# A change to a kernel

A Trainium2 kernel in raw Bass. Each change is traced through the code before it is run; then its result is given, and at the end why.

## The inputs

From the reference program:

~~~python
D_MODEL = 1024
BATCH = 1
SEQ = 512
DEPTH = 1
GRID_W = 64
CTX_LEN = 256
D_FF = 2816
MACARON_WEIGHT = 0.5
S5_WIDTH = 512
S5_GROUP = 16
S5_GROUPS = S5_WIDTH // S5_GROUP
S5_STATE = 64
GLA_HEADS = 4
GLA_DK = 64
GLA_DV = 128
GLA_KEY = GLA_HEADS * GLA_DK
GLA_VAL = GLA_HEADS * GLA_DV
GLA_GATE_RANK = 16
GLA_GATE_NORM = 16.0
GLA_CHUNK = 64
N_DIR = 2
N_BRANCH = 2
N_MOD = 9
RMS_EPS = 1e-6
D_IN = S5_WIDTH + 2 * GLA_KEY + 2 * GLA_VAL + N_DIR * GLA_GATE_RANK + N_BRANCH * D_MODEL
kernel_name = 'hybrid_s5_gla_macaron_dit_layer'
f32 = jnp.float32
~~~

The reference program's inputs, by name, type and shape:

~~~text
x: float32 [1, 512, 1024]
c: float32 [1, 1024]
ctx: float32 [1, 256, 1024]
c_ctx: float32 [1024]
ada_w: float32 [1, 1024, 9216]
ada_b: float32 [1, 9216]
ffn1_norm: float32 [1, 1024]
ffn1_w_gate: float32 [1, 1024, 2816]
ffn1_w_up: float32 [1, 1024, 2816]
ffn1_w_down: float32 [1, 2816, 1024]
mix_norm: float32 [1, 1024]
w_in: float32 [1, 1024, 4128]
s5_lambda_re: float32 [1, 2, 32, 64]
s5_lambda_im: float32 [1, 2, 32, 64]
s5_log_dt: float32 [1, 2, 32]
s5_b_re: float32 [1, 2, 32, 64, 16]
s5_b_im: float32 [1, 2, 32, 64, 16]
s5_c_re: float32 [1, 2, 32, 16, 64]
s5_c_im: float32 [1, 2, 32, 16, 64]
s5_d: float32 [1, 512]
s5_glu_w: float32 [1, 512, 512]
s5_glu_b: float32 [1, 512]
s5_out: float32 [1, 512, 1024]
gla_gate_up: float32 [1, 2, 16, 256]
gla_gate_b: float32 [1, 2, 256]
gla_norm: float32 [1, 512]
gla_out: float32 [1, 512, 1024]
w_o: float32 [1, 1024, 1024]
ffn2_norm: float32 [1, 1024]
ffn2_w_gate: float32 [1, 1024, 2816]
ffn2_w_up: float32 [1, 1024, 2816]
ffn2_w_down: float32 [1, 2816, 1024]
final_norm: float32 [1024]
~~~

## The kernel

This version passes the check below. Parts that the changes do not touch are left out, as marked.

~~~python
from contextlib import ExitStack
import math
import numpy as np
import concourse.bass as bass
from concourse import mybir
F32 = mybir.dt.float32
F32R = mybir.dt.float32r
I32 = mybir.dt.int32
ALU = mybir.AluOpType
ACT = mybir.ActivationFunctionType
AX = mybir.AxisListType
P = 128
D = 1024
KD = D // P
FF = 2816
NL, NC = 512, 256
NT = NL + NC
# ... lines 18 to 22 left out
CH = 8
NCH = NT // CH
# ... lines 25 to 33 left out
SEG = 4
NSEG = FF // P // SEG
TAIL = FF // P - NSEG * SEG
# ... lines 37 to 39 left out
class Seg:
    def __init__(self, jobs, tiles, side):
        self.jobs, self.step = jobs, 2 if side else 1
        self.down0 = 2 * tiles * self.step
        self.count = self.down0 + KD
    def gu(self, v):
# ... lines 46 to 48 left out
    def down(self, k):
        return self.jobs + self.down0 + k
class Part:
    def __init__(self, reps, tiles, side, segs, units, jobs):
        self.reps, self.tiles, self.side, self.segs, self.units, self.jobs = reps, tiles, side, segs, units, jobs
        self.useg = 2 * tiles + 4
        self.jseg = Seg(0, tiles, side).count
def _parts(spec):
    parts, segs, units, jobs = [], 0, 0, 0
    for reps, tiles, side in spec:
        p = Part(reps, tiles, side, segs, units, jobs)
        parts.append(p)
        segs, units, jobs = segs + reps, units + reps * p.useg, jobs + reps * p.jseg
    return parts, jobs
BATCHES = G // 8
assert BATCHES == NSEG - 1
PARTS1, FFN1_JOBS = _parts([(1, SEG, False), (NSEG - 1, SEG, True), (1, TAIL, False)])
PARTS2, FFN2_JOBS = _parts([(NSEG, SEG, False), (1, TAIL, False)])
# ... lines 67 to 72 stand in the diff
    for name, count in parts:
        table[name] = n
        n += count
    table["end"] = n
_number(UNIT, [("ffn1", FFN_UNITS), ("u", 4), ("glr", 1), ("k", 2), ("q", 2), ("r", 4), ("v", 4), ("ga", 8),
               ("gb", 8), ("glu", 2), ("ma", 4), ("mb", 4), ("wo", 8), ("ffn2", FFN_UNITS)])
_number(JOB, [("vec", 1), ("x", KD), ("ada0", 1), ("lam", 1), ("norm0", 2), ("ada1", 1), ("ffn1", FFN1_JOBS), ("norm1", 2),
              ("u", CH), ("glr", 1), ("k", 2), ("q", 2), ("ada8", 1), ("chunks", 28), ("v", 4), ("vt", 6),
              ("ga", 8), ("gb", 8), ("z0", 1), ("y", 8), ("yt", 4), ("z1", 1), ("glu", 4), ("gla", 38), ("ybt", 4), ("mb", KD),
              ("wo", KD), ("norm2", 2), ("ffn2", FFN2_JOBS), ("norm3", 2), ("out", 4)])
NADA = 9 * KD
# ... lines 84 to 127 left out
def build(nc, a, out):
# ... lines 129 to 154 left out
    vt = place("vt", [P, P], F32)
    mod = place("mod", [P, NADA, 2], F32)
    amul = place("amul", [P, 3, KD, 2], F32)
# ... lines 158 to 172 left out
    act_hi = place("act_hi", [P, SEG, NT], F32R)
    act_lo = place("act_lo", [P, SEG, NT], F32R)
    silu = place("silu", [P, 2, NT], F32)
    gu = place("gu", [P, 2, NT], F32)
# ... lines 177 to 268 left out
    def lat(j):
        return ps[:, 2 * (j % 4), :]
    def ctx_(j):
        return ps[:, 2 * (j % 4) + 1, :]
    def both(j, n):
        return ps[:, 2 * (j % 4):2 * (j % 4) + 2, 0:n]
    def ada_cols(j, c0=0):
        return lat(j)[:, c0:c0 + 2 * KD].rearrange("p (t v) -> p t v", v=2)
    ADA_COL = 384
    with ExitStack() as es:
        def sem(name):
            return es.enter_context(nc.semaphore(name))
        job_done = sem("job_done")
        slot_read = [sem(f"slot_read{s}") for s in range(4)]
        w_here = [sem(f"w_here{s}") for s in range(4)]
        w_split = sem("w_split")
        hi_made = sem("hi_made")
        ada_here0 = [sem(f"ada_first{s}") for s in range(ADA_RING0)]
        ada_here = [sem(f"ada_here{s}") for s in range(ADA_RING)]
        ada_used = sem("ada_used")
        acc_ok = sem("acc_ok")
# ... lines 290 to 292 left out
        s5_in = sem("s5_in")
        s5_own = sem("s5_own")
        s5_in_used = sem("s5_in_used")
# ... lines 296 to 301 stand in the diff
        ssq_ok = sem("ssq_ok")
        rstd_ok = sem("rstd_ok")
        xn_ok = sem("xn_ok")
# ... lines 305 to 315 left out
        k_ok = sem("k_ok")
# ... lines 317 to 354 left out
        def is_done(eng, j):
            eng.wait_ge(job_done, j + 1)
# ... lines 357 to 359 left out
        def _(sp):
            def unit(n, src, view):
                s = n % 4 if isinstance(n, int) else None
                sp.wait_ge(w_split, n + 1)
                sp.dma_start(view, src).then_inc(w_here[s], 16)
            def raw(s, k, c):
                return w_raw[:, s, 0:k * c].rearrange("p (k c) -> p k c", k=k)
            def ada_src(g, k):
                return a["ada_w"][0][P * k:P * k + P, bass.ds(g * D, D)]
# ... lines 369 to 375 stand in the diff
            for t in range(2):
                sp.dma_start(x_in[:, 4 + t, :], a["ctx"][0, P * t:P * t + P, :]).then_inc(x_landed, 16)
            for k in range(KD):
                for g in (1, 0):
                    s = 2 * (k % (ADA_RING0 // 2)) + g
                    past = k - ADA_RING0 // 2
                    if past >= 0:
                        if g:
                            sp.wait_ge(acc_ok, 2 * past + 2)
                        else:
                            sp.wait_ge(ada_used, past + 1)
                    sp.dma_start(ada_w0[:, s, :], ada_src(g, k)).then_inc(ada_here0[s], 16)
            def s5_batch(i):
                sp.wait_ge(s5_in_used, i + 1)
                gs = bass.ds(i * 8, 8)
                for d in range(NDIR):
                    for q, name in enumerate(("s5_b_re", "s5_b_im")):
                        src = a[name][0, d, gs].rearrange("g p c -> p g c")
                        sp.dma_start(bm[64 * q:64 * q + 64, d, :, :], src).then_inc(s5_in, 16)
                        sp.dma_start(bms[64 - 64 * q:128 - 64 * q, d, :, :], src).then_inc(s5_in, 16)
                    for q, name in enumerate(("s5_c_re", "s5_c_im", "s5_c_re")):
                        sp.dma_start(c_in[:, d, q, :], a[name][0, d, gs].rearrange("g c p -> (g c) p"))\
                            .then_inc(s5_in, 16)
            def ffn(first, pre, parts, with_ada):
                wg, wu, wd = (a[f"{pre}_{w}"][0] for w in ("w_gate", "w_up", "w_down"))
                gu_src = [w.rearrange("(k p) c -> p k c", p=P) for w in (wg, wu)]
                wd_src = wd.rearrange("(k p) c -> p k c", p=P)
                def seg(part, i):
                    tiles = part.tiles
# ... lines 405 to 410 stand in the diff
                        s = (u0 + v) % 4
# ... lines 412 to 431 stand in the diff
                for q in range(4):
                    unit(n + q, w_in[:, 2 * q:2 * q + 2, c0:c0 + 512], raw((n + q) % 4, 2, 512))
            def tall(n, count, c0, c=P):
# ... lines 435 to 438 left out
            sp.wait_ge(xn_ok, 2 * KD)
            sp.dma_start(x_scr, x[:, :, 0:NL]).then_inc(x_spilled, 16)
# ... lines 441 to 447 left out
            sp.wait_ge(b_out, 16 + 16 * 4 * BATCHES)
            is_done(sp, JOB["ada8"])
            for b in range(8):
                if b >= 3:
                    sp.wait_ge(st_used, b - 2)
# ... lines 453 to 458 left out
            for q in range(2):
                sp.wait_ge(c_out[q], 16 + 32 * BATCHES)
            sp.wait_ge(k_out, 16 + 32 * BATCHES)
            for b in range(8):
                if b >= 3:
                    sp.wait_ge(st_used, 8 + b - 2)
# ... lines 465 to 467 left out
                for g in range(4):
                    lags = bass.AP(k_scr.tensor, (g0 + g) * 15 * GC, [[GC, CH], [G * 15 * GC, GC], [1, P]])
                    sp.dma_start(stream2[b % 3][:, 0, g, :], lags).then_inc(st_here[b % 3], 16)
# ... lines 471 to 477 left out
            for name, w in (("ma", "s5_out"), ("mb", "gla_out")):
                src = a[w][0].rearrange("(k p) c -> p k c", p=P)
# ... lines 480 to 483 left out
            for q in range(8):
                n = UNIT["wo"] + q
                if q == 4:
                    is_done(sp, JOB["mb"] + KD - 1)
                    sp.dma_start(x[:, :, 0:NL], x_scr).then_inc(x_back, 16)
                unit(n, w_o[:, :, P * q:P * q + P], raw(n % 4, KD, P))
            ffn(UNIT["ffn2"], "ffn2", PARTS2, False)
            for t in range(4):
                sp.wait_ge(outc_ok, t + 1)
                sp.dma_start(out[0, P * t:P * t + P, :], out_sb[:, t % 2, :]).then_inc(out_done[t % 2], 16)
            for s in range(2):
                sp.wait_ge(out_done[s], 32)
        @block.gpsimd
        def _(pool):
            pool.sem_inc(w_split, 4)
# ... lines 499 to 505 left out
            def parts(s, cols, made):
# ... lines 507 to 509 left out
                pool.tensor_tensor(w_lo[:, s, 0:cols], w_raw[:, s, 0:cols], w_hi[:, s, 0:cols].bitcast(F32),
                                   ALU.subtract).then_inc(w_split, 1)
# ... lines 512 to 515 left out
            def ffn(units, jobs, parts_, fresh):
                def seg(part, i):
                    js = Seg(jobs + part.jobs, part.tiles, part.side)
                    for v in range(part.useg):
                        n = units + part.units + v
                        pool.wait_ge(w_here[n % 4], i * (4 * part.useg) + 16 * (n // 4 + 1))
                        if not (fresh and n < 4):
                            user = js.gu(v - 4) if v >= 4 else js.jobs - KD + 2 * v + 1
                            pool.wait_ge(job_done, i * part.jseg + (user + 1))
# ... lines 525 to 535 stand in the diff
                split(n, 8 * 2 * RANK if n == UNIT["glr"] else 1024)
                if n == UNIT["u"] + 3:
                    pool.wait_ge(h_ok, 2 * KD)
                    pool.memset(zmask[:, :], 1.0).then_inc(pool_own, 1)
# ... lines 540 to 551 left out
        def _(pe):
            def split_mm(terms):
                last = None
                first = True
                for n, term in enumerate(terms):
                    if len(term) == 2:
                        pe.wait_ge(*term)
                        continue
                    sh, sl, moving = term
                    for q, (st, part) in enumerate(((sl, 0), (sh, 1), (sh, 0))):
                        for mv in moving:
                            last = pe.matmul(mv[2], st, mv[part], start=(first and q == 0),
                                             stop=(n == len(terms) - 1 and q == 2))
                    first = False
                return last
            def wv(s, k, c):
                return [w[:, s, 0:k * c].rearrange("p (k c) -> p k c", k=k) for w in (w_hi, w_lo)]
# ... lines 569 to 572 left out
            transpose(lat(JOB["vec"])[:, 0:P], vecs[:, :]).then_inc(job_done, 1)
            pe.wait_ge(x_landed, 16 * 6)
            for k in range(KD):
# ... lines 576 to 580 left out
                last.then_inc(job_done, 1)
# ... lines 582 to 584 left out
            for k in range(KD):
# ... lines 586 to 590 left out
                last.then_inc(ada_used if k < KD - 1 else job_done, 1)
# ... lines 592 to 596 left out
            transpose(lat(j)[:, DG:2 * DG], lam_in[:, 1, :]).then_inc(job_done, 1)
            def s5_side(i, v, j):
                h = v // 2
                pe.wait_ge(bp_ok, i * 8 + (v + 1))
                if v % 2 == 0:
                    if v == 0:
                        pe.wait_ge(s5_in, i * (16 * 14) + 16 * 14)
                        for d in range(NDIR):
                            for q in range(2):
                                c = (2 * d + q) * P
                                transpose(ctx_(j)[:, c:c + P],
# ... lines 608 to 610 left out
                else:
                    lag0 = h % 2
                    for g in range(4):
                        last = pe.matmul(lat(j)[0:GC, P * g:P * g + P], bb[:, h % 2, 4 * (h // 2) + g, :],
# ... lines 615 to 630 stand in the diff
                wait_read(pe, j)
                for t in range(n // P):
                    last = pe.matmul(lat(j)[:, t:t + 1], ssq[:, P * t:P * t + P], ones[:, 0:1], start=True, stop=True)
                last.then_inc(job_done, 1)
                wait_read(pe, j + 1)
                pe.wait_ge(rstd_ok, norm_count[0])
                for t in range(n // P):
                    o = lat(j + 1)[:, P * t:P * t + P] if t < 4 else ctx_(j + 1)[:, P * (t - 4):P * (t - 3)]
                    last = pe.matmul(o, rstd_w[:, t, :], ident[:, :], start=True, stop=True)
                last.then_inc(job_done, 1)
            norm_count = [0]
            def ffn(units, jobs, parts, n, norms, act_base):
                two = n == NT
                def seg(part, i):
                    tiles = part.tiles
                    u0 = units + part.units
                    un = i * part.useg + u0
                    js = Seg(jobs + part.jobs, tiles, part.side)
                    def slot_free(j):
                        pe.wait_ge(slot_read[j % 4], j // 4 + i * (part.jseg // 4))
                    for v in range(2 * tiles):
# ... lines 652 to 660 stand in the diff
                            if v == 0 and part.segs == 0:
                                terms.append((h_ok, KD * norms + k + 1))
                            if two:
                                mv = [(h_hi[:, k, 384 * q:384 * q + 384], h_lo[:, k, 384 * q:384 * q + 384],
                                       (lat, ctx_)[q](j)[:, 0:384]) for q in range(2)]
                            else:
                                mv = [(h_hi[:, k, 0:NL], h_lo[:, k, 0:NL], lat(j))]
                            terms.append((wh[:, k, :], wl[:, k, :], mv))
                        split_mm(terms).then_inc(job_done, 1)
# ... lines 670 to 697 stand in the diff
            norm_sum(JOB["norm1"], NT)
            def wide_jobs(n, j0, count, cols, rows):
                for t in range(count):
                    j = j0 + t
                    if t == 0:
                        pe.wait_ge(w_split, n + 8)
                    wait_read(pe, j)
                    terms = []
                    for k in range(KD):
# ... lines 707 to 709 left out
                        mv = [(w_hi[:, s, 512 * (k % 2):512 * (k % 2) + 512], w_lo[:, s, 512 * (k % 2):512 * (k % 2) + 512],
                               lat(j)[0:rows, :])]
                        terms.append((cols(h_hi, k, t), cols(h_lo, k, t), mv))
                    split_mm(terms).then_inc(job_done, 1)
            def tall_jobs(n, j0, count, toks, c=P):
                for t in range(count):
                    j = j0 + t
                    pe.wait_ge(w_split, n + t + 5)
                    wait_read(pe, j)
                    wh, wl = wv((n + t) % 4, KD, c)
                    terms = []
                    for k in range(KD):
                        mv = [(h_hi[:, k, 0:NL], h_lo[:, k, 0:NL], lat(j)[0:c, :])]
# ... lines 723 to 725 left out
                    split_mm(terms).then_inc(job_done, 1)
# ... lines 727 to 731 left out
            def turn_u(b, j):
# ... lines 733 to 739 left out
                last.then_inc(job_done, 1)
            def state_inputs(b, j):
# ... lines 742 to 752 left out
                last.then_inc(job_done, 1)
                if b % 2:
                    is_done(pe, j)
                    pe.sem_inc(st_used, 1)
# ... lines 757 to 764 left out
            for t in range(6):
# ... lines 766 to 772 left out
                last.then_inc(job_done, 1)
            tall_jobs(UNIT["ga"], JOB["ga"], 8, NL)
            tall_jobs(UNIT["gb"], JOB["gb"], 8, NL)
            def gate_logits(p):
# ... lines 777 to 782 left out
                last.then_inc(job_done, 1)
# ... lines 784 to 786 left out
            for b in range(8):
# ... lines 788 to 798 left out
                last.then_inc(job_done, 1)
                is_done(pe, j)
                pe.sem_inc(st_used, 1)
            for c in range(4):
# ... lines 803 to 809 left out
                last.then_inc(job_done, 1)
            gate_logits(1)
            pe.wait_ge(yl_ok, 4)
            for q in range(2):
                n = UNIT["glu"] + q
                pe.wait_ge(w_split, n + 5)
                wh, wl = wv(n % 4, 4, 256)
                for h in range(2):
                    j = JOB["glu"] + 2 * q + h
                    wait_read(pe, j)
                    split_mm([(wh[:, k, P * h:P * h + P], wl[:, k, P * h:P * h + P],
                               [(y_hi[:, k, :], y_lo[:, k, :], lat(j))]) for k in range(4)]).then_inc(job_done, 1)
            def out_product(name, t, j, yh, yl):
                n = UNIT[name] + t // 2
                pe.wait_ge(w_split, n + 5)
                wait_read(pe, j)
                wh, wl = wv(n % 4, 4, 256)
                c = slice(P * (t % 2), P * (t % 2) + P)
                terms = []
# ... lines 829 to 841 left out
            for p in range(4):
# ... lines 843 to 878 left out
                for t in range(4):
# ... lines 880 to 893 left out
                    last.then_inc(job_done, 1)
                ma_jobs("out", p)
            pe.wait_ge(ybtok_ok, 1)
            for c in range(4):
# ... lines 898 to 901 left out
                last.then_inc(job_done, 1)
            for t in range(KD):
                out_product("mb", t, JOB["mb"] + t, yb_hi, yb_lo)
            for q in range(KD):
                n, j = UNIT["wo"] + q, JOB["wo"] + q
                pe.wait_ge(w_split, n + 5)
                wait_read(pe, j)
                wh, wl = wv(n % 4, KD, P)
                terms = []
# ... lines 911 to 914 left out
                split_mm(terms).then_inc(job_done, 1)
# ... lines 916 to 919 left out
            for t in range(4):
# ... lines 921 to 925 left out
                last.then_inc(job_done, 1)
        @block.scalar
        def _(act):
# ... lines 929 to 936 left out
            for name, n in rows:
                src = a[name]
                while len(src.shape) > 1:
                    src = src.rearrange("a b -> (a b)") if len(src.shape) == 2 else src.rearrange("a b c -> (a b c)")
                act.dma_start(vecs[r0:r0 + n, :], src.rearrange("(r p) -> r p", p=P)).then_inc(vec_in, 16)
# ... lines 942 to 953 left out
            act.activation(vt[:, :], lat(j)[:, 0:P], ACT.Copy).then_inc(slot_read[j % 4], 1)
# ... lines 955 to 958 left out
            for k in range(KD):
# ... lines 960 to 962 left out
                act.activation(x[:, k, NL:NT], ctx_(j)[:, 0:NC], ACT.Copy).then_inc(slot_read[j % 4], 1)
# ... lines 964 to 984 left out
            def norm(q, j, n):
                for k in range(KD):
# ... lines 987 to 992 left out
                    act.activation(silu[:, k % 2, 0:n], x[:, k, 0:n], ACT.Square).then_inc(sq_ok, 1)
# ... lines 994 to 1000 left out
                act.wait_ge(cols_ok, q + 1)
                for k in range(KD):
                    act.wait_ge(xn_ok, KD * q + k + 1)
                    parts = [(slice(0, NL), 0)] + ([(slice(NL, NT), 1)] if n == NT else [])
                    for c, v in parts:
# ... lines 1006 to 1012 stand in the diff
                        jg, ju = js.gu(2 * f), js.gu(2 * f + 1)
                        dst, src = silu[:, f % 2, 0:n], lat(jg)
                        if n == NT:
                            dst, src = dst.rearrange("p (b c) -> p b c", b=2), both(jg, 384)
                        act.wait_ge(job_done, (jg + 1) + i * part.jseg)
                        act.activation(dst, src, ACT.Silu).then_inc(slot_read[jg % 4], 1)
                        if part.side:
                            j = js.side(2 * f)
# ... lines 1021 to 1028 stand in the diff
                        if n == NT and part.segs == 0 and f == 1:
                            s5_trig()
                        if part.side and f % 2:
                            act.wait_ge(k_ok, i * 2 + (f // 2 + 1))
# ... lines 1033 to 1045 stand in the diff
                j = JOB["u"] + s
                is_done(act, j)
                act.activation(u_tok[:, :, CH - 1 - s, :], lat(j)[0:NCH, :].rearrange("p (g c) -> p g c", c=GC), ACT.Copy)\
                    .then_inc(slot_read[j % 4], 1)
# ... lines 1050 to 1069 left out
            for name, b, j in CHUNK_JOBS:
                is_done(act, j)
                if name == "ut":
                    act.activation(ut[:, 4 * b:4 * b + 4, :], lat(j)[:, 0:4 * NCH].rearrange("p (g c) -> p g c", g=4),
                                   ACT.Copy).then_inc(slot_read[j % 4], 1)
                elif name == "r":
                    act.activation(r_sb[:, b, :], lat(j), ACT.Silu).then_inc(slot_read[j % 4], 1)
                else:
                    src = lat(j)[:, 0:4 * NCH].rearrange("p (g c) -> p c g", g=4)
# ... lines 1079 to 1083 left out
                    act.activation(xs[:, 0:nctx, dgs], ctxs, ACT.Copy).then_inc(slot_read[j % 4], 1)
            for q in range(4):
                evac_tokens(JOB["v"] + q, v_t[:, q, :], NT, P)
            for t in range(6):
                j = JOB["vt"] + t
                is_done(act, j)
                act.activation(v_sb[:, t, :], lat(j), ACT.Copy).then_inc(slot_read[j % 4], 1)
# ... lines 1091 to 1126 left out
            for c in range(4):
                j = JOB["yt"] + c
                is_done(act, j)
                src = lat(j).rearrange("p (t k) -> p t k", t=CH)
                act.activation(token_order(y32[:, c, :]), src, ACT.Copy)
                act.activation(token_order(y_hi[:, c, :]), src, ACT.Copy).then_inc(yh_ok, 1)
            softplus(1)
            for c in range(4):
# ... lines 1135 to 1141 left out
                if c == 3:
                    for e in range(4):
                        act.activation(ya_hi[:, e, :], y32[:, e, :], ACT.Copy).then_inc(glu_sig, 1)
            taken_ma = [0]
            def take_ma(name, p):
                for _ in range(MA_AFTER.get((name, p), 0)):
# ... lines 1148 to 1150 left out
                    act.activation(ma[:, t, :], lat(j), ACT.Copy).then_inc(slot_read[j % 4], 1)
                    taken_ma[0] += 1
            for p in range(4):
# ... lines 1154 to 1165 left out
                for t in range(4):
# ... lines 1167 to 1171 left out
                    act.sem_inc(o_ok, 1)
# ... lines 1173 to 1180 left out
            for c in range(4):
                j = JOB["ybt"] + c
                was_read(act, j)
                act.activation(yb_hi[:, c, :], r_sb[:, c, :], ACT.Copy).then_inc(ybh_ok, 1)
            for t in range(KD):
                act.wait_ge(m32_ok, t + 1)
                act.activation(m_hi[:, t, :], mt[:, t % 2, 2, :], ACT.Copy).then_inc(mh_ok, 1)
# ... lines 1188 to 1194 stand in the diff
                is_done(act, j)
                if t >= 2:
                    act.wait_ge(out_done[t % 2], 16)
                act.activation(out_sb[:, t % 2, :].rearrange("p (b c) -> p b c", b=2), both(j, 512), ACT.Copy)\
                    .then_inc(slot_read[j % 4], 1)
                was_read(act, j)
                act.sem_inc(outc_ok, 1)
        @block.vector
        def _(dve):
# ... lines 1204 to 1208 left out
            TT, TS, STT = dve.tensor_tensor, dve.tensor_scalar, dve.scalar_tensor_tensor
# ... lines 1210 to 1213 left out
            dve.sem_inc(s5_in_used, 1)
            dve.sem_inc(b_out, 16)
            dve.sem_inc(k_out, 16)
            for q in range(2):
                dve.sem_inc(c_out[q], 16)
# ... lines 1219 to 1292 left out
            def s5_b(i, h):
# ... lines 1294 to 1296 left out
                s5_link(i, dve.tensor_copy(pw[:, :, :, :],
                                           powers[:, :, :, bass.ds(i * 8 + (G * (h % 2) + 4 * (h // 2)), 4)]))
                TT(bp[:, :, :, :], half_power(0, CH, rev), half_matrix(bb, h, CH), ALU.mult)
                s5_link(i, TT(tmp, half_power(1, CH, rev), half_matrix(bbs, h, CH), ALU.mult))
                TT(bp[:, :, :, :], bp[:, :, :, :], tmp, ALU.add).then_inc(bp_ok, 1)
            def s5_c(i, h):
                dve.wait_ge(bp_ok, i * 8 + (2 * h + 1))
                dve.wait_ge(c_out[h % 2], i * 32 + (16 * (h // 2) + 16))
                o, rev = cp[:, h % 2, :, :, :], h % 2 == 1
                TT(o, half_power(0, 9, rev), half_matrix(cm, h, 9), ALU.mult)
                s5_link(i, TT(ptmp[:, :, :, :], half_power(1, 9, rev), half_matrix(cms, h, 9), ALU.mult))
                TT(o, o, ptmp[:, :, :, :], ALU.subtract).then_inc(bp_ok, 1)
            def s5_lags(i, h, j, read):
                src = lat(j)[0:GC, :].rearrange("p (g t c) -> p g t c", g=4, c=GC)
                if h % 2 == 0:
                    dve.wait_ge(k_out, i * 32 + (16 * (h // 2) + 16))
                    dve.tensor_copy(kf[:, :, 7:15, :], src).then_inc(slot_read[j % 4], 1)
                    read()
                    return
                dve.tensor_copy(kf[:, :, 0:7, :], src[:, :, 0:7, :])
                TT(kf[:, :, 7, :], src[:, :, 7, :], kf[:, :, 7, :], ALU.add).then_inc(slot_read[j % 4], 1)
                dve.wait_ge(bp_ok, i * 8 + min(2 * h + 3, 8))
                tmp = ptmp[0:GC, :, 0, :]
                s5_link(i, TT(tmp, dg5[:, bass.ds(i * 8 + 4 * (h // 2), 4)].unsqueeze(2).to_broadcast([GC, 4, GC]),
                              ident[0:GC, 0:GC].unsqueeze(1).to_broadcast([GC, 4, GC]), ALU.mult))
                TT(kf[:, :, 7, :], kf[:, :, 7, :], tmp, ALU.add).then_inc(k_ok, 1)
# ... lines 1323 to 1346 stand in the diff
                    dve.tensor_copy(ssq[:, 0:n], silu[:, 0, 0:n]).then_inc(ssq_ok, 1)
                else:
                    dve.wait_ge(ssq_ok, KD * q + k)
                    TT(ssq[:, 0:n], ssq[:, 0:n], silu[:, k % 2, 0:n], ALU.add).then_inc(ssq_ok, 1)
            def norm_root(j, n):
                was_read(dve, j)
                link(dve.reciprocal(root[:, 0:n // P], root[:, 0:n // P]))
                dve.tensor_copy(rstd_w[:, 0:n // P, :], root[:, 0:n // P].unsqueeze(2).to_broadcast([P, n // P, P]))\
# ... lines 1355 to 1357 left out
            def norm(q, n):
                j = JOB[f"norm{q}"]
                is_done(dve, j + 1)
                if q == 3:
# ... lines 1362 to 1365 left out
                    dve.sem_inc(slot_read[(j + 1) % 4], 1)
                    return
                parts = [(slice(0, NL), 0)] + ([(slice(NL, NT), 1)] if n == NT else [])
                def xn(k):
# ... lines 1370 to 1374 left out
                    if k == KD - 1:
                        dve.wait_ge(xn_ok, KD * q + KD)
                        dve.sem_inc(slot_read[(j + 1) % 4], 1)
                dve.wait_ge(cols_ok, q + 1)
                xn(0)
                for k in range(KD):
# ... lines 1381 to 1384 left out
                    for c, v in parts:
                        ins = STT(h_lo[:, k, c], gu[:, k % 2, c], mod[:, 24 * q + k, v:v + 1],
                                  h_hi[:, k, c].bitcast(F32), ALU.add, ALU.subtract)
                    ins.then_inc(h_ok, 1)
            def ffn(jobs, parts, n, q, act_base):
                def seg(part, i):
                    tiles = part.tiles
                    js = Seg(jobs + part.jobs, tiles, part.side)
                    a0 = act_base + part.segs * SEG
                    s5_n[0] = 0
                    def done(j):
# ... lines 1396 to 1410 stand in the diff
                                dve.sem_inc(s5_in_used, 1)
# ... lines 1412 to 1429 stand in the diff
                            if f_ == 2:
                                s5_powers()
                        if part.side:
                            j = js.side(2 * f_ + 1)
                            if f_ + 1 < SEG:
                                s5_b(i, f_ + 1)
# ... lines 1436 to 1441 stand in the diff
                        ins = STT(x[:, k, 0:NL], lat(j), mod[:, g, 0:1], x[:, k, 0:NL], ALU.mult, ALU.add)
                        if n == NT:
                            ins = STT(x[:, k, NL:NT], ctx_(j)[:, 0:NC], mod[:, g, 1:2], x[:, k, NL:NT],
                                      ALU.mult, ALU.add)
                        ins.then_inc(slot_read[j % 4], 1)
                        if tiles == TAIL and k:
                            add_square(q + 1, k - 1, n)
                    if tiles == TAIL:
                        add_square(q + 1, KD - 1, n)
# ... lines 1451 to 1461 stand in the diff
                if k >= 2:
                    add_square(0, k - 2, NT)
            for k in range(KD - 2, KD):
                add_square(0, k, NT)
            s5_lambda()
            norm_root(JOB["norm0"], NT)
# ... lines 1468 to 1474 stand in the diff
            ffn(JOB["ffn1"], PARTS1, NT, 0, 0)
            scale_cols(1, 80)
            scale_cols(2, 88)
            norm_root(JOB["norm1"], NT)
            norm(1, NT)
# ... lines 1480 to 1486 stand in the diff
                if not first:
                    dve.wait_ge(scan_step, count)
                TT(st1[:, :], prev, lam8[:, 0, :], ALU.mult).then_inc(scan_step, 1)
# ... lines 1490 to 1492 left out
                TT(cur, cur, st1[:, :], ALU.add).then_inc(scan_step, 1)
                dve.wait_ge(scan_step, count + 4)
                TT(cur, cur, st2[:, :], ALU.add).then_inc(scan_step, 1)
# ... lines 1496 to 1503 left out
            dve.tensor_copy(hb[:, :, :], xs[:, NC // CH - 1:NC // CH - 1 + LCH, G:DG][:, ::-1, :]).then_inc(states_ok, 1)
# ... lines 1505 to 1507 left out
            def cumulate(p):
# ... lines 1509 to 1514 left out
                dve.sem_inc(slot_read[j % 4], 1)
# ... lines 1516 to 1522 left out
                TT(g_d[:, :].rearrange("p (c t) -> p c t", t=LC), gv[:, :, last:last + 1].to_broadcast([P, 12, LC]),
                   gv, ALU.subtract).then_inc(z_d, 1)
# ... lines 1525 to 1542 left out
            for c in range(4):
                j = JOB["yt"] + c
                dve.wait_ge(yh_ok, c + 1)
                TT(y_lo[:, c, :], y32[:, c, :], y_hi[:, c, :].bitcast(F32), ALU.subtract).then_inc(yl_ok, 1)
                dve.sem_inc(slot_read[j % 4], 1)
# ... lines 1548 to 1551 left out
            for c in range(4):
                dve.wait_ge(glu_sig, c + 1)
                dve.wait_ge(ya_ok, 4)
                TT(ya_lo[:, c, :], y32[:, c, :], ya_hi[:, c, :].bitcast(F32), ALU.subtract).then_inc(yal_ok, 1)
            for p in range(4):
# ... lines 1557 to 1568 left out
                nth = 0
                prev = None
                for half in range(2):
# ... lines 1572 to 1591 left out
                    dve.sem_inc(slot_read[j % 4], 1)
                dve.sem_inc(s_ok, 1)
# ... lines 1594 to 1600 left out
            TT(ov, ov, oms[:, :].unsqueeze(2).to_broadcast([P, 16, DV]), ALU.mult).then_inc(ybtok_ok, 1)
            def yb_low(c):
                dve.wait_ge(ybh_ok, c + 1)
                TT(yb_lo[:, c, :], r_sb[:, c, :], yb_hi[:, c, :].bitcast(F32), ALU.subtract).then_inc(yb_ok, 1)
# ... lines 1605 to 1613 left out
            def m_low(t):
                dve.wait_ge(mh_ok, t + 1)
                TT(m_lo[:, t, :], mt[:, t % 2, 2, :], m_hi[:, t, :].bitcast(F32), ALU.subtract).then_inc(m_ok, 1)
# ... lines 1617 to 1663 left out
~~~

## The check

Each version is built for the chip and then run in the instruction-level simulator with its race detector on. The run must end, and the outputs must be finite and agree with the reference within bounds. A version can fail by a data race, a semaphore race, a deadlock, NaN or inf, wrong values, a read of memory that it has not written, or a refusal by the build. The simulator fills memory that was never written with NaN and refuses most reads of bytes that still belong to an earlier tile. The race detector takes semaphore waits and drains, with what follows from them, as order. Queue order serves between TensorE's matmuls and transposes, except in the row-tile case below; on another engine it does not order a compute instruction's write after an earlier compute instruction's read, whatever the distance. It also counts as data races, when nothing orders them, two engines on one PSUM bank and 32-partition quadrant, reads included; two matmuls from different row tiles of one tiling mode into one bank and quadrant; and two Pool instructions in which different Q7 cores both read or both write the same 16 partitions, the cores being counted from each operand's start partition. A wait on an engine's compute instruction covers its earlier compute instructions. Most reads of SBUF or PSUM bytes last written under another tensor's name are refused, padding included.

## Change 1, to the kernel above

~~~diff
--- before.py
+++ after.py
@@ -67,6 +67,11 @@
 ADA_START = 2
 ADA_RING0, ADA_RING = 6, 2
 ADA_LAST = ADA_START + NSEG + 1
+ADA_BOTH = 5
+def ada_vecs(g):
+    return 2 if g < ADA_BOTH else 1
+def ada_added(g, k):
+    return sum(KD * ada_vecs(q) for q in range(1, g)) + k * ada_vecs(g)
 UNIT, JOB = {}, {}
 def _number(table, parts):
     n = 0
@@ -296,6 +301,7 @@
         x_landed = sem("x_landed")
         silu_c = sem("silu_c")
         cols_ok = sem("cols_ok")
+        gu_ok = sem("gu_ok")
         act_hi_ok = sem("act_hi_ok")
         act_lo_ok = sem("act_lo_ok")
         sq_ok = sem("sq_ok")
@@ -369,7 +375,8 @@
             def ada_tile(g, k, first=False):
                 s = k % ADA_RING
                 if not first:
-                    sp.wait_ge(acc_ok, (g - 1) * 16 + (2 * (k - ADA_RING) + 2))
+                    before = KD * g + k - ADA_RING
+                    sp.wait_ge(acc_ok, ada_added(before // KD, before % KD + 1))
                 sp.dma_start(ada_w[:, s, :], ada_src(g, k)).then_inc(ada_here[s], 16)
             for t in range(4):
                 sp.dma_start(x_in[:, t, :], a["x"][0, P * t:P * t + P, :]).then_inc(x_landed, 16)
@@ -405,6 +412,10 @@
                     u0 = first + part.units
                     n = i * part.useg + u0
                     f0 = part.segs * SEG
+                    late = ADA_START + part.segs + i if with_ada and part.segs + i else None
+                    if late:
+                        for k in range(ADA_RING):
+                            ada_tile(late, k)
                     if part.side:
                         s5_batch(i)
                     for v in range(2 * tiles):
@@ -412,20 +423,21 @@
                         sp.wait_ge(w_split, n + (v + 1))
                         sp.dma_start(raw(s, KD, P), gu_src[v % 2][:, :, bass.ds(i * (SEG * P) + (f0 + v // 2) * P, P)])\
                             .then_inc(w_here[s], 16)
-                        if with_ada:
-                            for k in range(KD * v // (2 * tiles), KD * (v + 1) // (2 * tiles)):
-                                ada_tile(i + (ADA_START + part.segs), k, part.segs == 0 and k < ADA_RING)
+                        if with_ada and not late:
+                            ada_tile(ADA_START, v, v < ADA_RING)
+                        if late and 1 <= v < KD - 1:
+                            ada_tile(late, v + 1)
+                    if late:
+                        for k in range(2 * tiles + 1, KD):
+                            ada_tile(late, k)
                     for v in range(4):
                         s = (u0 + 2 * tiles + v) % 4
                         sp.wait_ge(w_split, n + (2 * tiles + v + 1))
                         sp.dma_start(raw(s, tiles, 256), wd_src[:, bass.ds(i * SEG + f0, tiles), 256 * v:256 * v + 256])\
                             .then_inc(w_here[s], 16)
                 for part in parts:
-                    if part.reps == 1:
-                        seg(part, 0)
-                    else:
-                        with sp.Fori(0, part.reps) as i:
-                            seg(part, i)
+                    for i in range(part.reps):
+                        seg(part, i)
             ffn(UNIT["ffn1"], "ffn1", PARTS1, True)
             w_in = a["w_in"][0].rearrange("(k p) c -> p k c", p=P)
             def wide(n, c0):
@@ -525,11 +537,8 @@
                         pool.sem_inc(slot_taken, 1)
                         parts(n % 4, part.tiles * 256 if v >= 2 * part.tiles else 1024, i * part.useg + (n + 1))
                 for part in parts_:
-                    if part.reps == 1:
-                        seg(part, 0)
-                    else:
-                        with pool.Fori(0, part.reps) as i:
-                            seg(part, i)
+                    for i in range(part.reps):
+                        seg(part, i)
             ffn(UNIT["ffn1"], JOB["ffn1"], PARTS1, True)
             n = UNIT["u"]
             while n < UNIT["ffn2"]:
@@ -615,16 +624,16 @@
                                          cp[:, h % 2, g, lag0:lag0 + 8, :].rearrange("p s c -> p (s c)"),
                                          start=True, stop=True)
                 last.then_inc(job_done, 1)
-            def ada_sums(cols):
+            def ada_sums(cols, vecs_):
                 for t in range(KD):
-                    for v in range(2):
+                    for v in range(vecs_):
                         last = pe.matmul(cols[:, t, v:v + 1], ada_acc[:, v, P * t:P * t + P], ones[:, 0:1],
                                          start=True, stop=True)
                 return last
             def ada_job(g, j):
-                pe.wait_ge(acc_ok, 16 * g)
+                pe.wait_ge(acc_ok, ada_added(g, KD))
                 wait_read(pe, j)
-                ada_sums(ada_cols(j)).then_inc(job_done, 1)
+                ada_sums(ada_cols(j), ada_vecs(g)).then_inc(job_done, 1)
             def norm_sum(j, n):
                 pe.wait_ge(ssq_ok, norm_count[0] * KD + KD)
                 norm_count[0] += 1
@@ -652,9 +661,10 @@
                         s, j = (u0 + v) % 4, js.gu(v)
                         pe.wait_ge(w_split, un + (v + 5))
                         slot_free(j)
-                        if two and v == 2 * tiles - 1:
-                            pe.wait_ge(acc_ok, i * 16 + 16 * (part.segs + ADA_START))
-                            ada_sums(ada_cols(j, ADA_COL))
+                        nth = part.segs + i
+                        if two and v == (3 if nth else 2 * tiles - 1):
+                            pe.wait_ge(acc_ok, ada_added(ADA_START + nth, KD))
+                            ada_sums(ada_cols(j, ADA_COL), ada_vecs(ADA_START + nth))
                         wh, wl = wv(s, KD, P)
                         terms = []
                         for k in range(KD):
@@ -670,28 +680,30 @@
                         if part.side:
                             slot_free(js.side(v))
                             s5_side(i, v, js.side(v))
-                    for v in range(4):
-                        s = (u0 + 2 * tiles + v) % 4
-                        pe.wait_ge(w_split, un + (2 * tiles + v + 5))
-                        wh, wl = wv(s, tiles, 256)
-                        for q in range(2):
-                            j = js.down(2 * v + q)
-                            slot_free(j)
-                            terms = []
-                            for k in range(tiles):
-                                if v == 0 and q == 0:
-                                    terms.append((act_lo_ok, i * SEG + (act_base + part.segs * SEG + k + 1)))
-                                mv = [(act_hi[:, k, 0:NL], act_lo[:, k, 0:NL], lat(j))]
-                                if two:
-                                    mv.append((act_hi[:, k, NL:NT], act_lo[:, k, NL:NT], ctx_(j)[:, 0:NC]))
-                                terms.append((wh[:, k, P * q:P * q + P], wl[:, k, P * q:P * q + P], mv))
-                            split_mm(terms).then_inc(job_done, 1)
+                    for half in range(2):
+                        for k in range(tiles):
+                            if half == 0:
+                                pe.wait_ge(act_lo_ok, i * SEG + (act_base + part.segs * SEG + k + 1))
+                            for e in range(4):
+                                v, q = 2 * half + e // 2, e % 2
+                                j = js.down(2 * v + q)
+                                if k == 0:
+                                    if q == 0:
+                                        pe.wait_ge(w_split, un + (2 * tiles + v + 5))
+                                    slot_free(j)
+                                wh, wl = wv((u0 + 2 * tiles + v) % 4, tiles, 256)
+                                c = slice(P * q, P * q + P)
+                                for r, (st, mv) in enumerate(((wl, act_hi), (wh, act_lo), (wh, act_hi))):
+                                    last = pe.matmul(lat(j), st[:, k, c], mv[:, k, 0:NL], start=(k == 0 and r == 0),
+                                                     stop=(k == tiles - 1 and r == 2))
+                                    if two:
+                                        last = pe.matmul(ctx_(j)[:, 0:NC], st[:, k, c], mv[:, k, NL:NT],
+                                                         start=(k == 0 and r == 0), stop=(k == tiles - 1 and r == 2))
+                                if k == tiles - 1:
+                                    last.then_inc(job_done, 1)
                 for part in parts:
-                    if part.reps == 1:
-                        seg(part, 0)
-                    else:
-                        with pe.Fori(0, part.reps) as i:
-                            seg(part, i)
+                    for i in range(part.reps):
+                        seg(part, i)
             norm_sum(JOB["norm0"], NT)
             ada_job(1, JOB["ada1"])
             ffn(UNIT["ffn1"], JOB["ffn1"], PARTS1, NT, 0, 0)
@@ -1006,7 +1018,7 @@
                         ins = act.activation(h_hi[:, k, c], gu[:, k % 2, c], ACT.Identity,
                                              bias=mod[:, 24 * q + k, v:v + 1])
                     ins.then_inc(h_hi_ok, 1)
-            def ffn(jobs, parts, n):
+            def ffn(jobs, parts, n, act_base):
                 def seg(part, i):
                     js = Seg(jobs + part.jobs, part.tiles, part.side)
                     for f in range(part.tiles):
@@ -1021,8 +1033,11 @@
                             act.wait_ge(job_done, (j + 1) + i * part.jseg)
                             s5_side(i, f, j)
                             s5_out(i, f, (slot_read[j % 4], (j // 4 + 1) + i * (part.jseg // 4)))
-                        act.wait_ge(slot_read[ju % 4], (ju // 4 + 1) + i * (part.jseg // 4))
-                        act.activation(act_hi[:, f, 0:n], gu[:, f % 2, 0:n], ACT.Copy).then_inc(act_hi_ok, 1)
+                        dst, src = act_hi[:, f, 0:n], lat(ju)
+                        if n == NT:
+                            dst, src = dst.rearrange("p (b c) -> p b c", b=2), both(ju, 384)
+                        act.wait_ge(gu_ok, i * SEG + (act_base + part.segs * SEG + f + 1))
+                        act.activation(dst, src, ACT.Copy).then_inc(act_hi_ok, 1)
                         if n == NT and part.segs == 0 and f == 0:
                             act.wait_ge(small_in, 16 * SMALL)
                             act.activation(s5t[:, 1, :], s5t[:, 0, :], ACT.Exp).then_inc(s5_act, 1)
@@ -1033,13 +1048,10 @@
                             act.dma_start(k_scr[:, bass.ds(i * 8 + 4 * (f // 2), 4), :, :], kf[:, :, :, :])\
                                 .then_inc(k_out, 16)
                 for part in parts:
-                    if part.reps == 1:
-                        seg(part, 0)
-                    else:
-                        with act.Fori(0, part.reps) as i:
-                            seg(part, i)
+                    for i in range(part.reps):
+                        seg(part, i)
             norm(0, JOB["norm0"], NT)
-            ffn(JOB["ffn1"], PARTS1, NT)
+            ffn(JOB["ffn1"], PARTS1, NT, 0)
             norm(1, JOB["norm1"], NT)
             act.wait_ge(h_ok, 2 * KD)
             for s in range(CH):
@@ -1188,7 +1200,7 @@
                 if t + 2 < KD:
                     load_gates(t + 2)
             norm(2, JOB["norm2"], NL)
-            ffn(JOB["ffn2"], PARTS2, NL)
+            ffn(JOB["ffn2"], PARTS2, NL, FF // P)
             norm(3, JOB["norm3"], NL)
             for t in range(4):
                 j = JOB["out"] + t
@@ -1323,24 +1335,26 @@
             def ada_add(g, k):
                 s = k % ADA_RING
                 tile = ada_w[:, s, :]
-                if isinstance(g, int) and g == 1:
+                if g == 1:
                     s = 2 * (k % (ADA_RING0 // 2)) + 1
                     tile = ada_w0[:, s, :]
                     dve.wait_ge(ada_here0[s], 16 * (k // (ADA_RING0 // 2) + 1))
                 else:
                     dve.wait_ge(ada_here[s], (g - ADA_START) * (16 * KD // ADA_RING) + 16 * (k // ADA_RING + 1))
-                for v in range(2):
+                for v in range(ada_vecs(g)):
                     if k == 0:
                         TS(ada_acc[:, v, :], tile, cs[:, k, v:v + 1], None, ALU.mult).then_inc(acc_ok, 1)
                     else:
-                        dve.wait_ge(acc_ok, (g - 1) * 16 + (2 * k + v - 1))
+                        dve.wait_ge(acc_ok, ada_added(g, k - 1) + v + 1)
                         STT(ada_acc[:, v, :], tile, cs[:, k, v:v + 1], ada_acc[:, v, :],
                             ALU.mult, ALU.add).then_inc(acc_ok, 1)
-            def ada_bias(cols, t):
-                return TT(mod[:, t, :], cols, vt[:, t].unsqueeze(2).to_broadcast([P, KD, 2]), ALU.add)
+            def ada_bias(cols, g):
+                t, n = slice(KD * g, KD * g + KD), ada_vecs(g)
+                return TT(mod[:, t, 0:n], cols[:, :, 0:n], vt[:, t].unsqueeze(2).to_broadcast([P, KD, n]), ALU.add)
             def scale_cols(q, g_row):
-                STT(amul[:, q, :, :], mod[:, 24 * q + 8:24 * q + 16, :], 1.0,
-                    vt[:, g_row:g_row + 8].unsqueeze(2).to_broadcast([P, 8, 2]), ALU.add, ALU.mult).then_inc(cols_ok, 1)
+                n = ada_vecs(3 * q + 1)
+                STT(amul[:, q, :, 0:n], mod[:, 24 * q + 8:24 * q + 16, 0:n], 1.0,
+                    vt[:, g_row:g_row + 8].unsqueeze(2).to_broadcast([P, 8, n]), ALU.add, ALU.mult).then_inc(cols_ok, 1)
             def add_square(q, k, n):
                 dve.wait_ge(sq_ok, KD * q + k + 1)
                 if k == 0:
@@ -1396,15 +1410,16 @@
                         dve.wait_ge(job_done, (j + 1) + i * part.jseg)
                     def read(j):
                         dve.wait_ge(slot_read[j % 4], (j // 4 + 1) + i * (part.jseg // 4))
-                    ada = ((0, 3), (3, 6), (6, 8), (8, 8)) if tiles == SEG else ((0, 5), (5, 8))
+                    nth = part.segs + i
+                    ada = ((0, 3), (3, 6), (6, 8), (8, 8))
                     for f_ in range(tiles):
                         jg, ju = js.gu(2 * f_), js.gu(2 * f_ + 1)
                         if part.side and f_ == 0:
                             s5_input(i)
                             s5_b(i, 0)
-                        if q == 0:
+                        if q == 0 and nth == 0:
                             for k in range(*ada[f_]):
-                                ada_add(i + (ADA_START + part.segs), k)
+                                ada_add(ADA_START, k)
                         if part.side:
                             if f_ == 0:
                                 read(js.side(0))
@@ -1412,18 +1427,18 @@
                             s5_c(i, f_)
                         read(jg)
                         done(ju)
+                        hi, lo, sl, up = act_hi[:, f_, 0:n], act_lo[:, f_, 0:n], silu[:, f_ % 2, 0:n], lat(ju)
                         if n == NT:
-                            dst, sl = (t[:, f_ % 2, :].rearrange("p (b c) -> p b c", b=2) for t in (gu, silu))
-                            src = both(ju, 384)
-                        else:
-                            dst, src, sl = gu[:, f_ % 2, 0:n], lat(ju), silu[:, f_ % 2, 0:n]
-                        if q == 0 and f_ == tiles - 1:
-                            ada_bias(ada_cols(ju, ADA_COL), bass.ds(i * KD + KD * (ADA_START + part.segs), KD))
-                        STT(dst, src, 0.5, sl, ALU.mult, ALU.mult).then_inc(slot_read[ju % 4], 1)
-                        read(ju)
+                            hi, lo, sl = (t.rearrange("p (b c) -> p b c", b=2) for t in (hi, lo, sl))
+                            up = both(ju, 384)
+                        if q == 0 and f_ == (1 if nth else tiles - 1):
+                            ada_bias(ada_cols(ju, ADA_COL), ADA_START + nth)
+                        STT(up, up, 0.5, sl, ALU.mult, ALU.mult).then_inc(gu_ok, 1)
+                        dve.wait_ge(gu_ok, i * SEG + (a0 + f_ + 1))
                         dve.wait_ge(act_hi_ok, i * SEG + (a0 + f_ + 1))
-                        TT(act_lo[:, f_, 0:n], gu[:, f_ % 2, 0:n], act_hi[:, f_, 0:n].bitcast(F32), ALU.subtract)\
-                            .then_inc(act_lo_ok, 1)
+                        TT(lo, up, hi.bitcast(F32), ALU.subtract).then_inc(act_lo_ok, 1)
+                        dve.wait_ge(act_lo_ok, i * SEG + (a0 + f_ + 1))
+                        dve.sem_inc(slot_read[ju % 4], 1)
                         if q == 0 and part.segs == 0:
                             if f_ == 0:
                                 s5_angle()
@@ -1436,6 +1451,9 @@
                             done(j)
                             s5_lags(i, f_, j, lambda: read(j))
                     for k in range(KD):
+                        if q == 0 and nth < NSEG and k % 4 == 0:
+                            for e in range(k, k + 4):
+                                ada_add(ADA_START + 1 + nth, e)
                         j = js.down(k)
                         done(j)
                         g = 24 * q + 16 + k
@@ -1451,11 +1469,8 @@
                     read(js.down(KD - 1))
                     assert not part.side or s5_n[0] == S5_LINKS
                 for part in parts:
-                    if part.reps == 1:
-                        seg(part, 0)
-                    else:
-                        with dve.Fori(0, part.reps) as i:
-                            seg(part, i)
+                    for i in range(part.reps):
+                        seg(part, i)
             dve.wait_ge(silu_c, 1)
             for k in range(KD):
                 ada_add(1, k)
@@ -1468,7 +1483,7 @@
             for g in range(ADA_START):
                 j = JOB[f"ada{g}"]
                 is_done(dve, j)
-                ada_bias(ada_cols(j), slice(KD * g, KD * g + KD)).then_inc(slot_read[j % 4], 1)
+                ada_bias(ada_cols(j), g).then_inc(slot_read[j % 4], 1)
             was_read(dve, j)
             scale_cols(0, 72)
             norm(0, NT)
@@ -1480,7 +1495,7 @@
             for k in range(KD):
                 ada_add(ADA_LAST, k)
             is_done(dve, JOB["ada8"])
-            ada_bias(ada_cols(JOB["ada8"]), slice(KD * ADA_LAST, KD * ADA_LAST + KD)).then_inc(slot_read[JOB["ada8"] % 4], 1)
+            ada_bias(ada_cols(JOB["ada8"]), ADA_LAST).then_inc(slot_read[JOB["ada8"] % 4], 1)
             for b in range(12, 16):
                 was_read(dve, CJ["xs", b])
             def step(prev, cur, count, first=False):
~~~

### Trace

1. The hunks in order.
- Helpers: `ada_vecs(g)` is 2 for g<5, else 1; `ada_added` counts `acc_ok`. New semaphore `gu_ok`.
- SP: `ada_tile` waits `ada_added`; tiles of group `late` move to the start of a segment; `Fori` becomes `range` on all five engines.
- PE: `ada_sums` uses `ada_vecs`, placed at v==3 when nth>0; down jobs run four at a time with k outermost.
- ACT: `act_hi` is copied from PSUM slot `ju` after `gu_ok`.
- DVE: `ada_add`, `ada_bias`, `scale_cols` are narrowed; the STT works in place in PSUM; `slot_read[ju % 4]` moves after `act_lo`; the next group's `ada_add` moves into the down loop.

2. Constants. FF//P=22, SEG=4, NSEG=5, TAIL=2, BATCHES=4, ADA_LAST=8. PARTS1: segs 0 (useg 12, jseg 16), segs 1 ×4 with side (jseg 24), segs 5 tail (useg 8, jseg 12). nth runs 0..5, groups 2..7. `ada_added(g,KD)` is 16, 32, 48, 64 for g=1..4, then 72, 80, 88, 96.

3. DVE `acc_ok`. Adds run in order g=1, g=2 (gu loop of nth 0), g=3+nth in down loops for nth 0..4 (3..7), then g=8. The wait `ada_added(g,k-1)+v+1` for g=2,k=1,v=0 is 17, equal to the old 16+2-1; for g=5,k=1 it is 65, the first increment of group 5. The k==0 overwrite of `ada_acc` follows `done(ju)` of the job that carried the previous sums (v=7 for nth 0, v=3 otherwise), so TensorE has finished reading.

4. SP ring. `ada_tile(3,0)`: before=22, `ada_added(2,7)`=30, the read of tile (2,6). `ada_tile(3,1)` waits 32; `ada_tile(6,0)` waits `ada_added(5,7)`=71. Per late segment k=0,1 come first, then v=1..6 give k=2..7; in the tail v=1..3 give 2..4 and `range(5,8)` gives 5..7. Eight tiles per group, matching the `ada_here` formula. Does SP deadlock? DVE adds (3,0..3) before `done(down(0))` of seg 0. SP issues (3,2) after unit v=1 of seg 1, which waits `w_split` n+2, the split of seg 0's down unit 1; Pool's user for it is `gu(5)` of seg 0. (3,3) and (3,4) need down units 2, 3, users `gu(6)`, `gu(7)`. (3,5) follows v=4, needing the split of seg 1's unit 0, user `down(1)` of seg 0; DVE needs (3,5) at k=4, after freeing down 0..3. (3,7) follows v=6, needing unit 2 of seg 1, user `down(5)`, whose slot was freed at down 1. All reachable. In the tail, down units are issued after (7,7), which DVE of seg 4 consumes with no need of them. No cycle. Group 8's SP lines are left out; a call of `ada_tile(8,k)` would wait 87, 88, ... consistently.

5. PE down loop. Half 0: v=0,1, jobs down 0..3; half 1: v=2,3, down 4..7. Four consecutive jobs fill four slots, each with its own `lat` and `ctx_` bank, so every `start` clears only its own bank. `job_done` increments come at k==tiles-1 in order e=0..3. Unit v=1's split needs `gu(5)` (tail: `gu(1)`), already done. `slot_free(down3)` needs the slot four jobs back: without side that is `gu(7)`, freed after `act_lo` f=3, which needs no down job; with side it is `side(7)`, freed in `s5_lags`. The weight release `js.jobs - KD + 2*v + 1` still marks the last user of down unit v.

6. `act_lo` overwritten in the next segment: DVE ends each segment with `read(js.down(KD-1))` after `done`, so ordered. `act_hi`: ACT waits `gu_ok`, incremented by DVE after those same waits.

7. `silu[:, f%2]` rewrite by ACT at f+2 follows ACT's `gu_ok` wait at f, which covers the STT's read. `gu_ok` counts: ffn1 ends at 22; ACT's ffn2 base is 22; DVE's ffn2 call is left out, and its `a0` already indexes `act_hi_ok` with the same formula.

8. PSUM slot `ju`, three engines. STT: in-place, one PSUM address as input and output, fp32, one PSUM tensor input; legal. ACT reads after `gu_ok`. DVE's `TT(lo, up, hi)` waits `gu_ok` and `act_hi_ok`, one PSUM input. The slot is freed after `act_lo_ok`. `ada_bias` reads `lat(ju)[:,384:400]` just before the STT, so `gu_ok` covers it before ACT touches the bank. The STT writes columns 0:384, disjoint from the bias read on the same engine. With step 2 (side), `gu(v)` and `side(v)` alternate, so ACT's `s5_side` and DVE use other slots. ACT writing F32R `act_hi` from PSUM matches `y_hi` in the unchanged code, output in SBUF.

9. `ada_sums` in job `gu(3)`: after `slot_free(j)`, then `split_mm` starts at 0:384; `start` clears bits, not data, as the Trainium skill's PSUM page states, so the sums survive. In `split_mm`, with `first and q==0` both `lat` and `ctx_` get `start`. DVE reads at f_=1, ju=`gu(3)`, also in the tail. Acc wait: group 2+nth was added in the prior down loop, no dependence on this segment's jobs.

10. Which `mod` columns are read? Groups are shift, scale, gate per q. Column 1 is now written for g=0..4 only. Norm q=0 reads g=0,1 both columns; ffn1 down reads g=24*0+16+k, group 2, column 1, written by `ada_bias` at nth 0, f_=3, before the down loop. Norm q=1 (NT) reads groups 3 and 4 column 1: written. `scale_cols(1)`: `ada_vecs(4)`=2; `scale_cols(2)`: `ada_vecs(7)`=1, norm 2 uses NL with column 0 only. Group 5 is the mixer gate, read in the `wo` residual in left-out lines; `x[:, :, 0:NL]` is restored and `lat` alone is used by `wo`, consistent with column 0. ffn2 has n=NL and reads group 8 column 0.

11. Same-engine RAW: `ada_bias` for g=2 carries no increment, and `mod` is read in the down STT. The following STT increments `gu_ok` and DVE waits on it, which covers the earlier write. For group 7, many waits lie before `scale_cols(2)`. ACT's read of `mod` in norm 1 sits behind `cols_ok`.

12. `slot_read` increments: the `sem_inc` follows the `act_lo_ok` wait; one per job as before. Could a later ACT increment on the same slot pass it? The next job in that slot waits `slot_free` first, so no. The `late` expression: `part.segs + i` is 0 for seg 0, giving None. `bass.ds` now receives plain integers, as it did for parts with reps 1. `s5_link` and its unrolled semaphore values are linear in i and unchanged; its lines are left out.

13. Removed waits: ACT's `slot_read[ju]` wait is replaced by `gu_ok`; DVE's `read(ju)` by DVE's own wait on `gu_ok`. `gu` is now only used in `norm`. DVE's `read(jg)` still orders `silu` before the STT.

14. No fault follows from the printed lines. The riskiest new access is ACT's read of slot `ju` between two DVE accesses of that bank, closed by `act.wait_ge(gu_ok, ...)` and `dve.wait_ge(act_hi_ok, ...)`; next is the SP ring, traced free of cycles in step 4. The forecast is a pass.

Verdict before the run: it passes the check (chance of passing: 77 in 100).

### Result

The version failed with a data race.

~~~text
RaceCondition: Single-core race (core 0)
WRITE(ptmp_145) without proper synchronization with prior op READ(ptmp_145) which is DVE instruction #231, but this WRITE is only synchronized with DVE instructions through #230.
Prior Instruction I-11349 : DVE TensorTensor wait:S[s5_own]>=13 out=[dt.float32@kf_135_set+112:[[960, 16], [240, 4], [1, 16]]] in=[dt.float32@kf_135_set+112:[[960, 16], [240, 4], [1, 16]], dt.float32@ptmp_145_set:[[576, 16], [144, 4], [1, 16]]] op=AluOpType.add  update:S[k_ok]++1
Current Instruction I-11353 : DVE TensorTensor out=[dt.float32@ptmp_145_set:[[576, 128], [1, 576]]] in=[dt.float32@pw_137_set+36:[[72, 128], [1, 4], [4, 9], [0, 16]], dt.float32@cms_142_set+64:[[256, 128], [16, 4], [0, 9], [1, 16]]] op=AluOpType.mult  update:S[s5_own]++1
~~~

## Trying a fix

In the message, DVE #231 is the read: the last add of `s5_lags`, which reads `ptmp` through `tmp` and increments `k_ok`. The write is the `ptmp` product in the next `s5_c`; DVE is ordered only through #230. After `s5_lags(i, 1)` comes `s5_c(i, 2)`. Its `bp_ok` wait, i*8+5, counts `s5_b(i, 2)`, issued before those lags. Formerly `ada_add` of tiles 6 and 7 ran between them, and tile 7's `acc_ok` wait counted tile 6's increments, issued after the lag add. The condition `if q == 0 and nth == 0:` removed that incidental order. A repair can be a DVE wait on the add's own `k_ok`, count i*2+h//2+1. Placed in `s5_lags`, it covers both odd h; even h already waits through `read()`.

~~~diff
--- before.py
+++ after.py
@@ -1333,4 +1333,5 @@
                               ident[0:GC, 0:GC].unsqueeze(1).to_broadcast([GC, 4, GC]), ALU.mult))
                 TT(kf[:, :, 7, :], kf[:, :, 7, :], tmp, ALU.add).then_inc(k_ok, 1)
+                dve.wait_ge(k_ok, i * 2 + (h // 2 + 1))
             def ada_add(g, k):
                 s = k % ADA_RING
~~~

The wait counts the increment of the very add that reads `ptmp`, so the next product is ordered after it. The count matches the scalar engine's existing `k_ok` wait, two per side segment, and only an earlier DVE instruction must finish, so no new cycle arises. Later `k_ok` increments follow the wait. The remaining risk is another order that the removed `ada_add` calls supplied to left-out lines, or a fault further on in the run. Chance of passing: 84 in 100.

The patched version passed the check.

The run confirms that the wait on `k_ok` closes the reported race and that no other fault shows in the check; the patched version was not run on a chip. The patch cures the fault with real order. The wait at h=1 also holds the first product of `s5_c`, which does not write `ptmp`. At h=3 it is spare, since `read(js.down(KD - 1))` precedes the next `s5_b`, which writes `ptmp` next. A `k_ok` wait in `s5_c` at h=2 would also do.

## Why change 1 failed

The rule comes from the check: outside TensorE, queue order does not order a compute instruction's write after an earlier compute instruction's read, and a wait on an engine's compute instruction covers that engine's earlier compute instructions. Before the change, an `acc_ok` wait inside `ada_add`, made for `ada_acc`, protected `ptmp` as a side effect.

The Trainium skill's page "VectorE: DVE Perf Modes" measures stale same-engine reads after writes, which is the other direction; no run here tries this one on a chip.

The trace in hindsight. Step 13, "Removed waits", listed only ACT's `slot_read[ju]` wait and DVE's `read(ju)`. Step 1 had noted that "the next group's `ada_add` moves into the down loop", but no step asked what else its `acc_ok` waits had ordered in the `f_` loop. Step 3 checked their values and the overwrite of `ada_acc`. Step 12 set `s5_link` and its unrolled semaphore values aside as "linear in i and unchanged"; unchanged lines can still lose their order when their neighbours leave.

The printed code sufficed. Listing DVE's instructions from `f_ == 1` to `f_ == 2` of a side segment puts `s5_lags` directly before `s5_c`, with no wait that counts the last add of `s5_lags`. The left-out `s5_link` body could not have closed it, as no call of `s5_link` comes between that add and the issue of the next `ptmp` product.

Step 14's "No fault follows from the printed lines" is false. The counts of steps 3 and 4 (17, 65, 30, 32, 71) hold on recount. Step 5's `gu(7)` and f=3 hold for segments of four tiles only; in the tail the job four back from `down(3)` is `gu(3)`, freed after `act_lo` f=1, and the conclusion stands. The trace named no second fault.

To carry over. When a block that holds a wait is moved or made conditional, list the accesses that the wait had ordered, whatever it was made for, and check that each pair on the same bytes, at least one of them a write, and each pair that the check counts as a race without that, such as two engines on one PSUM bank and 32-partition quadrant, reads included, still has the order it needs. Between compute instructions of one engine other than TensorE, queue order is not enough for a write after an earlier read.
